# A change to a kernel

A Trainium2 kernel in raw Bass. Each change is traced through the code before it is run; then its result is given, and at the end why.

## The inputs

From the reference program:

~~~python
D_MODEL = 1024
BATCH = 1
SEQ = 128
DEPTH = 4
DEC_BATCH = 1
DEC_SEQ = 128
PAST_LEN = 128
GRID_W = 64
N_MIXERS = 4
N_LAYERS_FOURIER = (DEPTH + 3) // 4
N_LAYERS_NA = (DEPTH + 2) // 4
N_LAYERS_GMLP = (DEPTH + 1) // 4
N_LAYERS_SSD = DEPTH // 4
N_MOD = 6
EPS = 1e-6
NEG_INF = -1e30
FNET_GROUPS = 8
FNET_GROUP_DIM = D_MODEL // FNET_GROUPS
NA_HEADS = 16
NA_HEAD_DIM = D_MODEL // NA_HEADS
NA_WIN_ROWS_MAX = 8
NA_WIN_COLS = 16
NA_COL_BLOCK = 16
NA_COL_BAND = NA_COL_BLOCK + NA_WIN_COLS
CTX_Q_BLOCK = 128
GMLP_CHUNK = 128
GMLP_DFF = 2 * D_MODEL
GMLP_GROUPS = 8
GMLP_GROUP_DIM = GMLP_DFF // GMLP_GROUPS
SSD_D_INNER = 2 * D_MODEL
SSD_HEAD_DIM = 64
SSD_HEADS = SSD_D_INNER // SSD_HEAD_DIM
SSD_GROUPS = 8
SSD_STATE = 128
SSD_CONV = 4
SSD_CHUNK = 128
SSD_CONV_DIM = SSD_D_INNER + 2 * SSD_GROUPS * SSD_STATE
SSD_PROJ = SSD_D_INNER + SSD_CONV_DIM + 2 * SSD_HEADS
MOE_GROUPS = 4
MOE_EXPERTS_PER_GROUP = 4
MOE_EXPERTS = MOE_GROUPS * MOE_EXPERTS_PER_GROUP
~~~

The reference program's inputs, by name, type and shape:

~~~text
x_prompt: float32 [1, 128, 1024]
x_sample: float32 [1, 128, 1024]
cache_k: float32 [1, 1, 16, 128, 64]
cache_v: float32 [1, 1, 16, 128, 64]
state_ssm_fwd: float32 [1, 1, 32, 64, 128]
state_ssm_bwd: float32 [1, 1, 32, 64, 128]
c: float32 [1, 1024]
c_ctx: float32 [1024]
ada_w: float32 [4, 1024, 6144]
ada_b: float32 [4, 6144]
norm1_g: float32 [4, 1024]
norm2_g: float32 [4, 1024]
final_g: float32 [1024]
fnet_w_o: float32 [1, 1024, 1024]
na_w_qkv: float32 [1, 1024, 3072]
na_w_o: float32 [1, 1024, 1024]
na_rpb: float32 [1, 16, 15, 31]
gmlp_w_in: float32 [1, 1024, 4096]
gmlp_g_v: float32 [1, 2048]
gmlp_w_s: float32 [1, 8, 128, 128]
gmlp_b_s: float32 [1, 8, 128]
gmlp_w_out: float32 [1, 2048, 1024]
ssd_w_in: float32 [1, 1024, 6208]
ssd_conv_w: float32 [1, 4, 4096]
ssd_conv_b: float32 [1, 4096]
ssd_a_log: float32 [1, 2, 32]
ssd_dt_bias: float32 [1, 2, 32]
ssd_d_skip: float32 [1, 32]
ssd_g_norm: float32 [1, 2048]
ssd_w_out: float32 [1, 2048, 1024]
moe_w_gr: float32 [4, 1024, 4]
moe_b_gr: float32 [4, 4]
moe_w_er: float32 [4, 1024, 16]
moe_b_er: float32 [4, 16]
moe_w_gate: float32 [4, 16, 1024, 512]
moe_w_up: float32 [4, 16, 1024, 512]
moe_w_down: float32 [4, 16, 512, 1024]
~~~

## The kernel

This version passes the check below. Parts that the changes do not touch are left out, as marked.

~~~python
import numpy as np
import concourse.bass as bass
from concourse import mybir
from contextlib import ExitStack
FP32 = mybir.dt.float32
ALU = mybir.AluOpType
ACT = mybir.ActivationFunctionType
AX = mybir.AxisListType
P = 128
D = 1024
DC = D // P
S = 2
T = S * P
DEPTH = 4
EPS = 1e-6
RING = 4
SLOT_COLS = 512
# ... lines 18 to 20 left out
E = 16
EG = 4
FF = 512
NR = EG + E
GDFF = 2048
SG = 8
HPG = 4
SH = 32
XBC = 4096
# ... lines 30 to 35 stand in the diff
QUARTERS = 4
def ada_names(l, rounds=range(ROUNDS)):
    return [f"A{l}.{r}.{q}" for r in rounds for q in range(QUARTERS)]
# ... lines 39 to 44 left out
    head, after = late_ada(n)
# ... lines 46 to 61 left out
LOADS = [(n, w) for n in range(DEPTH) for w in MIX[n] + MOE]
AT = {nw: k for k, nw in enumerate(LOADS)}
# ... lines 64 to 77 left out
    room, before, use = [None] * len(LOADS), [None] * len(LOADS), [0] * len(LOADS)
    last, uses, entered = {}, [0] * (RING + 3), set()
# ... lines 80 to 98 left out
        last[b] = k
# ... lines 100 to 106 left out
VEC_AT, _n = {}, 0
for _name, _w in VECS:
# ... lines 109 to 115 stand in the diff
    with ctx:
        def sb(name, shape):
            return ctx.enter_context(nc.sbuf_tensor(name, shape, FP32))
        def sem(name):
            return ctx.enter_context(nc.semaphore(name))
        ring = sb("ring", [P, RING, DC * SLOT_COLS])
        hid = sb("hid", [P, S, D])
        xn = sb("xn", [P, S, D])
        at = sb("at", [P, DC, T])
# ... lines 125 to 128 left out
        condp = sb("condT", [P, DC, 32])
        biasT = sb("biasT", [P, 2, P])
        adarow = sb("adarow", [P, SLOT_COLS])
# ... lines 132 to 138 stand in the diff
        outtmp = sb("outtmp", [P, 2, SLOT_COLS])
        rt = sb("rt", [P, 24, S, EG])
        rlog = sb("rlog", [P, S, NR])
        rsel = sb("rsel", [P, S, EG, EG])
        posr = sb("posr", [P, S + 1, E])
        sel16 = sb("sel16", [P, S, E])
# ... lines 145 to 166 left out
        squares = [carve(10240, 1, D), carve(5376, 1, D)]
# ... lines 168 to 172 left out
        ft = carve(1024, DC, T)
# ... lines 174 to 179 left out
        oT = at
# ... lines 181 to 185 left out
        uT = carve(0, 16, T)
# ... lines 187 to 210 left out
        psum = ctx.enter_context(nc.psum_tensor("psum", [P, 8, 512], FP32))
        ps = [psum[:, i, :] for i in range(8)]
        def bank(i, *shape):
            v = ps[i][:, :int(np.prod(shape))]
            if len(shape) == 2:
                v = v.rearrange("p (a b) -> p a b", a=shape[0])
            elif len(shape) == 3:
                v = v.rearrange("p (a b c) -> p a b c", a=shape[0], b=shape[1])
            return v
# ... lines 220 to 222 left out
        def mat(name):
            return mats[:, MAT_AT[name], :]
# ... lines 225 to 233 left out
        slot_done = sem("slot_done")
        vecs_in, mats_in, consts_in = sem("vecs_in"), sem("mats_in"), sem("consts_in")
# ... lines 236 to 241 left out
        turn_mm, mod_ready = sem("turn_mm"), sem("mod_ready")
        finalg_in = sem("finalg_in")
        gsc_ready = sem("gsc_ready")
        gate_saved, gate_in = sem("gate_saved"), sem("gate_in")
# ... lines 246 to 252 stand in the diff
        sel_ready, pos_mm, ov_known = sem("sel_ready"), sem("pos_mm"), sem("ov_known")
        onehot_ready, gt_mm, gt_ev = sem("onehot_ready"), sem("gt_mm"), sem("gt_ev")
# ... lines 255 to 268 left out
        sp_mm, sp_ev = sem("spatial_mm"), sem("gated_ready")
# ... lines 270 to 281 left out
        h0_in = [sem("h0_in_even"), sem("h0_in_odd")]
# ... lines 283 to 289 stand in the diff
            return w[rows0:rows0 + D, cols].rearrange("(c p) n -> p c n", p=P)
# ... lines 291 to 293 left out
        def _(sp):
            def room_free(k):
                n = LOADS[k][0]
                if BEFORE[k] is not None:
                    sp.wait_ge(slot_done, BEFORE[k] + 1)
# ... lines 299 to 311 left out
            def dense_of(n, w):
# ... lines 313 to 320 left out
                src, j = {"Q": (a["na_w_qkv"], j), "I": (a["gmlp_w_in"], j), "X": (a["ssd_w_in"], 4 + j), "Z": (a["ssd_w_in"], j)}[kind]
                return block_of(src[0], 0, slice(j * SLOT_COLS, (j + 1) * SLOT_COLS))
            sp.dma_start(vecs[:, :], a["vecs"]).then_inc(vecs_in, 16)
            for k in ISSUE:
# ... lines 325 to 350 left out
                if w == f"D{LAST}.1":
                    sp.wait_ge(ov_known, n + 1)
                    flag = sp.value_load(ovi[0:1, 0:1], min_val=0, max_val=1)
                    with sp.If(flag > 0):
                        sp.wait_ge(v_go, 1 * n + 1)
                        with sp.Fori(0, E) as e:
                            for q, wn in enumerate(("moe_w_gate", "moe_w_up", "moe_w_down")):
# ... lines 358 to 362 left out
                                for h in range(2):
                                    c = 4 if q < 2 else 2
                                    dst = spill_w[h].rearrange("p (c n) -> p c n", c=c)
                                    src = rows[:, :, c * h:c * h + c, :].rearrange("o p c n -> p (o c) n")
# ... lines 367 to 370 left out
        def _(pool):
            pool.memset(condp[:, :, :], 0.0).then_inc(condp_zero, 1)
            def gate_spread(n, which):
                pool.wait_ge(ada_ev, 3 * n + which + 2)
                for h in range(2):
                    at0 = 64 * which + 32 * h
                    pool.dma_start(gate_rows[n, which][:, h * 512:(h + 1) * 512], gaterow[at0:at0 + S, :]).then_inc(gate_saved, 16)
                pool.wait_ge(gate_saved, 32 * (2 * n + which + 1))
                pool.dma_start(gate[:, which, :, :], gate_rows[n, which].partition_broadcast(P)).then_inc(gate_in, 16)
            for j in range(EG):
# ... lines 381 to 387 stand in the diff
                if n == 0:
                    gate_spread(0, 0)
                    gate_spread(0, 1)
                if l in small_in:
                    if n:
                        pool.wait_ge(h_ready, 8 * n)
# ... lines 394 to 479 left out
        def _(pe):
            def arrive(k):
                pe.wait_ge(full[ROOM[k]], (32 if ROOM[k] == RING + 2 else 16) * (USE[k] + 1))
# ... lines 483 to 487 left out
            def dense_tok(k, s, dst, src=at, c0=0, nk=DC, start=True, stop=True, cols=SLOT_COLS, wc0=0):
                for c in range(nk):
                    last = nc.tensor.matmul(dst, src[:, c0 + c, s * P:(s + 1) * P], slot(k)[:, wc0 + c, 0:cols],
                                            start=(start and c == 0), stop=(stop and c == nk - 1))
                return last
            def y_turned(u):
# ... lines 494 to 497 left out
                for c in range(2):
# ... lines 499 to 519 stand in the diff
                last = dense_tok(k, s, ps[out_bank(n, j, s)][:, :], xbcT, 4 * q, 4, q == 0, q == 3, wc0=4 * (q % 2))
                if s == 0 and q == 3:
                    last.then_inc(o_mm, 1)
                if s and q % 2:
                    last.then_inc(slot_done, 1)
            def ada_slot(n, w):
                l, r, q = (int(x) for x in w[1:].split("."))
                k = AT[n, w]
                arrive(k)
                if q == 0 and 3 * l + r:
                    pe.wait_ge(ada_ev, 3 * l + r)
                for c in range(2):
                    for g in range(4):
                        last = nc.tensor.matmul(ps[7][32 * g:32 * g + 32, :], condp[:, 2 * q + c, :],
                                                slot_rows(k)[:, c, g * SLOT_COLS:(g + 1) * SLOT_COLS],
                                                start=(q == 0 and c == 0), stop=False)
                last.then_inc(slot_done, 1)
                if q == QUARTERS - 1:
                    for m in range(4):
                        for g in range(4):
                            hh, i = divmod(l * NMOD * DC + r * 16 + g * 4 + m, 96)
                            last = nc.tensor.matmul(ps[7][32 * g:32 * g + 32, m * P:(m + 1) * P],
                                                    mats[0:96, MAT_AT["ident"], i:i + 1].to_broadcast([96, 32]),
                                                    biasT[0:96, hh, :], start=False, stop=(m == 3))
                    last.then_inc(ada_mm, 1)
            def ada_turned(l, r):
                pe.wait_ge(ada_ev, 3 * l + r + 1)
                if 3 * l + r:
                    pe.wait_ge(mod_ready, 3 * l + r)
                r0, r1 = ((0, P), (64, P), (0, 64))[r]
                g0, g1 = r0 // 32, r1 // 32
                chosen = mats[r0:r1, MAT_AT["ident"], :].rearrange("p (g i) -> p g i", g=4)[:, g0:g1, 0:S]
                turned = bank(6, NMOD * DC, S)[:, r * 16:(r + 1) * 16, :].rearrange("p (g m) s -> p g m s", g=4)
                for m in range(4):
                    last = nc.tensor.matmul(turned[:, g0:g1, m, :], adarow[r0:r1, m * P:(m + 1) * P], chosen, start=True, stop=True)
                last.then_inc(turn_mm, 1)
            def ada_after(n, j):
                if j in (1, 3):
# ... lines 558 to 575 stand in the diff
                at0 = VEC_AT["ada_b"][0] + 96 * hh
                last = nc.tensor.transpose(bank(5, 2, P)[0:96, hh, :], vecs[:, at0:at0 + 96], mat("ident"))
# ... lines 578 to 580 left out
            for n, l in enumerate(LAYERS):
# ... lines 582 to 590 left out
                if l == 0:
# ... lines 592 to 600 left out
                    def fourier_cols(u):
# ... lines 602 to 604 left out
                        for gi in range(2):
                            dst = bank(2 + u % 2, 2, P)[:, gi, :]
                            src = f1[:, u % 2, :].rearrange("p (g x c) -> p g x c", g=2, x=2)
                            nc.tensor.matmul(dst, src[:, gi, 0, :], mat("seq_c"), start=True, stop=False)
                            last = nc.tensor.matmul(dst, src[:, gi, 1, :], mat("seq_ns"), start=False, stop=True)
                        last.then_inc(f2_mm, 1)
                    for u in range(9):
# ... lines 612 to 615 left out
                        if u % 2 and u < 8:
# ... lines 617 to 623 stand in the diff
                        arrive(k)
                        if j < 4:
                            for mh in range(2):
# ... lines 627 to 631 left out
                                last.then_inc(slot_done if mh else qk_mm, 1)
# ... lines 633 to 642 left out
                            last = nc.tensor.transpose(bank(4 + h, 4, P)[:, c, :], kT[:, 4 * h + c, 0:P], mat("ident"))
# ... lines 644 to 682 left out
                    for i in range(U + 3):
# ... lines 684 to 686 left out
                            prob_transposes(i - 2)
# ... lines 688 to 694 stand in the diff
                        arrive(k)
# ... lines 696 to 708 left out
                    for g in range(SG):
                        if g >= 4:
                            pe.wait_ge(sp_ev, g - 3)
                        else:
                            pe.wait_ge(m_ev, 13 + g)
                        for ci in range(2):
                            for s in range(S):
                                c = 2 * g + ci
# ... lines 717 to 723 stand in the diff
                    for s in range(S):
                        last = dense_tok(k, s, ps[4][:, s * 64:(s + 1) * 64], cols=64)
                    last.then_inc(slot_done, 1)
# ... lines 727 to 770 left out
                        nc.tensor.transpose(ps[0][:, 0:P], xbcT[:, 2 * g, tok], mat("ident"))
                        nc.tensor.transpose(ps[0][:, P:2 * P], xbcT[:, 2 * g + 1, tok], mat("ident"))
                        nc.tensor.transpose(ps[0][:, 2 * P:3 * P], xbcT[:, 16 + g, tok], mat("ident"))
# ... lines 774 to 821 left out
                    pe.wait_ge(y_done, S * SG)
                    y_turned(S * SG - 1)
                    scan_map(n, 0, 1, 2)
# ... lines 825 to 863 stand in the diff
                    for t in range(2):
# ... lines 865 to 873 left out
                        last = nc.tensor.transpose(bank(3, S, P)[:, s, :], onehot_w[:, s, :], mat("ident"))
# ... lines 875 to 901 left out
                        last = nc.tensor.transpose(bank(2, 4, P)[:, c, :], actv[:, 0, c * P:(c + 1) * P], mat("ident"))
# ... lines 903 to 931 left out
                def spilled():
# ... lines 933 to 950 left out
                                last = nc.tensor.transpose(bank(2, 4, P)[:, c, :], actv[:, 0, c * P:(c + 1) * P], mat("ident"))
# ... lines 952 to 961 left out
                    pe.wait_ge(v_added, 33 * n + 2 * E + 1)
# ... lines 963 to 975 stand in the diff
                        gather(x + 1)
                    if x:
                        scatter(x - 1)
                    if x == LAST:
# ... lines 980 to 983 left out
                        with pe.Else():
                            pe.sem_inc(v_gu, 2 * E + 1)
# ... lines 986 to 990 left out
        def _(act):
# ... lines 992 to 997 left out
            def ada_evicted(l, r):
# ... lines 999 to 1003 left out
                elif r == 1:
# ... lines 1005 to 1007 left out
                    A(adarow[64:P, :], ps[7][64:P, :], ACT.Copy).then_inc(ada_ev, 1)
                else:
# ... lines 1010 to 1012 left out
                    A(gaterow[64:P, :], ps[7][64:P, :], ACT.Copy).then_inc(ada_ev, 1)
            def late_evicted(n, j):
                if j == 0:
                    ada_evicted(n, 1)
# ... lines 1017 to 1041 stand in the diff
                    ada_evicted(0, 0)
                norm_scaled(n, 0)
                if l == 0:
                    for u in range(8):
# ... lines 1046 to 1048 left out
                        A(f1[:, u % 2, :], ps[u % 2][:, :], ACT.Copy).then_inc(f1_ev, 1)
                    ada_evicted(0, 1)
                elif l == 1:
# ... lines 1052 to 1064 left out
                    for i in range(U + 2):
                        if i < U:
# ... lines 1067 to 1070 left out
                            for hh in range(2):
                                last = A(prob[:, i % 3, hh * w:(hh + 1) * w], ps[2 * (i % 2) + hh][:, 0:w], ACT.Exp,
                                         bias=nmax[:, i, hh:hh + 1], accum_out=esum[:, i, hh:hh + 1])
# ... lines 1074 to 1104 left out
                else:
# ... lines 1106 to 1143 left out
                    def y_square(s):
# ... lines 1145 to 1147 left out
                        A(at[:, :, :].rearrange("p a b -> p (a b)"), zs[:, s, :], ACT.Square,
                          accum_out=stat[:, 12 + s:13 + s]).then_inc(ysq, 1)
# ... lines 1150 to 1152 left out
                    def y_scaled(u):
                        s, g = divmod(u, SG)
                        act.wait_ge(yt_mm, u + 1)
                        for c in range(2):
                            last = A(xbcT[:, 2 * g + c, s * P:(s + 1) * P], ps[1 + u % 2][:, c * P:(c + 1) * P], ACT.Identity,
                                     scale=gn[:, 2 * g + c:2 * g + c + 1])
                        last.then_inc(yt_ev, 1)
                    for i in range(S * SG + 1):
# ... lines 1161 to 1169 left out
                        if 1 <= i <= SG:
# ... lines 1171 to 1173 left out
                            A(stout[:, (i - 1) % 2, :], ps[4][:, :], ACT.Copy).then_inc(off_ev, 1)
# ... lines 1175 to 1181 left out
                        if i >= 2:
                            y_scaled(i - 2)
# ... lines 1184 to 1201 stand in the diff
                        act.wait_ge(xg_mm, 2 * G + t + 1)
                        A(xg[:, x % 2, 4 * t:4 * t + 4, :], bank(4 + t, 4, P), ACT.Copy).then_inc(xg_ev, 1)
                    act.wait_ge(gt_mm, G + 1)
                    A(ghT[:, x % 3, :], ps[3][:, 0:T], ACT.Copy).then_inc(gt_ev, 1)
                def y_evicted(x):
                    act.wait_ge(slot_done, AT[n, f"D{x}.1"] + 1)
                    A(ysb[:, x % 2, :].rearrange("p (j n) -> p j n", j=2), psum[:, 6:8, :], ACT.Copy).then_inc(y_ev, 1)
                def spilled():
                    with act.Fori(0, E) as e:
                        for s in range(S):
                            act.wait_ge(v_gu, e * 2 + (33 * n + 2))
                            act.wait_ge(v_act, e * 2 + (33 * n + s + 1))
# ... lines 1214 to 1222 stand in the diff
                    A(sgl[:, 0, :], ps[0][:, :], ACT.Silu).then_inc(sg_ready, 1)
                    if x:
# ... lines 1225 to 1228 left out
                    A(actT[:, :, :], bank(2, 4, P), ACT.Copy).then_inc(actT_ev, 1)
# ... lines 1230 to 1242 left out
        def _(dve):
            V = nc.vector
            count = [0]
            def link(ins):
                count[0] += 1
                ins.then_inc(dve_chain, 1)
                dve.wait_ge(dve_chain, count[0])
# ... lines 1250 to 1253 left out
            def root_input(col_in, col_out, width, signal):
                link(V.tensor_scalar(stat[:, col_out:col_out + 1], stat[:, col_in:col_in + 1], 1.0 / width, EPS, ALU.mult, ALU.add))
                V.reciprocal(stat[:, col_out:col_out + 1], stat[:, col_out:col_out + 1]).then_inc(signal, 1)
            def norm_root(t, s):
                dve.wait_ge(sq_done, S * t + s + 1)
                root_input(s, 2 + s, D, var_ready)
            def norm_scale(t, s):
                dve.wait_ge(rstd_ready, S * t + s + 1)
                if t == 2 * len(LAYERS):
                    link(V.tensor_scalar(xn[:, s, :], hid[:, s, :], stat[:, 4 + s:5 + s], None, ALU.mult))
                    dve.wait_ge(finalg_in, 16)
# ... lines 1265 to 1280 stand in the diff
                if r == 0 and l >= 2:
                    dve.wait_ge(at_act, S * 2 * (l - 1))
                cols = (slice(0, 16), slice(24, 32), slice(32, 40))[r]
                V.tensor_copy(modt[:, cols, :], bank(6, NMOD * DC, S)[:, cols, :]).then_inc(mod_ready, 1)
                if r != 1:
                    w = r // 2
                    dve.wait_ge(mod_ready, 3 * l + r + 1)
                    g = vec("g1" if w == 0 else "g2")[:, l * DC:(l + 1) * DC]
                    V.scalar_tensor_tensor(gscs[l % 2][:, w, :, :], modt[:, (3 * w + 1) * DC:(3 * w + 2) * DC, :], 1.0,
                                           g.unsqueeze(2).to_broadcast([P, DC, S]), ALU.add, ALU.mult).then_inc(gsc_ready, 1)
# ... lines 1291 to 1297 stand in the diff
                        dve.wait_ge(o_mm, 2 * n + j + 1)
# ... lines 1299 to 1301 left out
                    if n == 3:
                        dve.wait_ge(yrstd, s + 1)
                        link(V.scalar_tensor_tensor(outtmp[:, i % 2, :], ps[out_bank(n, j, s)][:, :], stat[:, 16 + s:17 + s], gate[:, 0, s, cols],
                                                    ALU.mult, ALU.mult))
# ... lines 1306 to 1311 stand in the diff
                        norm_scale(t, s)
            def first_of_max(vals, m, tmp, onehot, signal=None):
                link(V.tensor_tensor(tmp, vals, m.to_broadcast([P, S, EG]), ALU.is_equal))
# ... lines 1315 to 1321 left out
            def route(n, l):
# ... lines 1323 to 1330 stand in the diff
                first_of_max(gl, one(0), R(3), R(4))
                link(V.tensor_tensor(rsel[:, :, :, :], by_group(rlog[:, :, EG:NR]),
                                     R(4).unsqueeze(3).to_broadcast([P, S, EG, EG]), ALU.mult))
                link(V.tensor_reduce(R(5), rsel[:, :, :, :].rearrange("p s g e -> p s e g"), AX.X, ALU.add))
                link(V.tensor_reduce(one(2), R(5), AX.X, ALU.max))
                V.tensor_tensor(R(6), R(5), one(2).to_broadcast([P, S, EG]), ALU.subtract).then_inc(rexp_in, 1)
# ... lines 1337 to 1343 left out
                V.tensor_tensor(by_group(sel16[:, :, :]), R(4).unsqueeze(3).to_broadcast([P, S, EG, EG]),
                                R(12).unsqueeze(2).to_broadcast([P, S, EG, EG]), ALU.mult).then_inc(sel_ready, 1)
# ... lines 1346 to 1350 left out
                link(V.tensor_tensor(R(13), R(13), one(5).to_broadcast([P, S, EG]), ALU.mult))
                link(V.tensor_tensor(by_group(w16[:, :, :]), R(4).unsqueeze(3).to_broadcast([P, S, EG, EG]),
# ... lines 1353 to 1359 stand in the diff
                link(V.tensor_scalar(spilt[:, 0:E], posr[:, S, :], float(CAP), None, ALU.is_gt))
                link(V.tensor_reduce(spilt[:, E:E + 1], spilt[:, 0:E], AX.X, ALU.max))
                V.tensor_copy(ovi[:, :], spilt[:, E:E + 1]).then_inc(ov_known, 1)
            def build_onehot(n, x):
# ... lines 1364 to 1372 left out
                V.tensor_tensor(heads(onehot_w[:, :, :]), heads(onehot[:, :, :]), of_pair(w16), ALU.mult).then_inc(onehot_ready, 1)
            for n, l in enumerate(LAYERS):
                if n == 0:
                    for s in range(S):
# ... lines 1377 to 1383 stand in the diff
                        dve.wait_ge(f2_mm, u + 1)
                        V.tensor_copy(ft[:, 2 * gp:2 * gp + 2, s * P:(s + 1) * P], bank(2 + u % 2, 2, P)).then_inc(ft_ready, 1)
                    modulation(0, 1)
# ... lines 1387 to 1390 left out
                    link(V.tensor_tensor(rpb, rpb, mat("na_mask").unsqueeze(1).to_broadcast([P, HEADS, P]), ALU.add))
# ... lines 1392 to 1448 left out
                else:
# ... lines 1450 to 1471 left out
                    for u in range(16):
# ... lines 1473 to 1475 left out
                        for tap, (o0, i0, w) in ((0, (2, 0, P - 2)), (1, (1, 0, P - 1)), (3, (0, 1, P - 1))):
                            for m in range(2):
                                c = 2 * u + m
                                x = xbcT[:, c, :].rearrange("p (s t) -> p s t", s=S)
                                src = bank(u % 4, 2, T)[:, m, :].rearrange("p (s t) -> p s t", s=S)
# ... lines 1481 to 1528 left out
                    for i in range(S * SG + 1):
# ... lines 1530 to 1533 left out
                        if i == 14:
# ... lines 1535 to 1546 stand in the diff
                    if PAIRS * n + x:
# ... lines 1548 to 1562 left out
                def spilled():
# ... lines 1564 to 1582 left out
                    dve.wait_ge(v_added, 33 * n + 2 * E + 1)
                dve.wait_ge(gate_in, 16 * (2 * n + 2))
# ... lines 1585 to 1590 stand in the diff
                    if x + 2 < PAIRS:
# ... lines 1592 to 1613 left out
_AS_GIVEN = ["x_prompt", "x_sample", "cache_v", "ada_w", "final_g", "fnet_w_o", "na_w_qkv", "na_w_o",
# ... lines 1615 to 1619 left out
def constant_matrices():
    i = np.arange(P)
    r, c = i[:, None], i[None, :]
    angle = 2 * np.pi * ((r * c) % P) / P
    grid_w, win = 64, 16
    qc, kc = r % grid_w, c % grid_w
# ... lines 1626 to 1632 stand in the diff
def lay_out(x):
    x = {k: np.asarray(v) for k, v in x.items()}
    arrays = {k: np.ascontiguousarray(x[k]) for k in _AS_GIVEN}
# ... lines 1636 to 1638 left out
              "conv_w": columns(x["ssd_conv_w"]), "conv_b": columns(x["ssd_conv_b"])}
# ... lines 1640 to 1646 stand in the diff
    arrays["rpb_band"] = np.ascontiguousarray(x["na_rpb"][0][:, rr, cc].transpose(1, 0, 2))
    arrays["cache_kT"] = np.ascontiguousarray(x["cache_k"][0, 0].reshape(DC, 2, P, HD).transpose(1, 3, 0, 2).reshape(P, DC, P))
    arrays["wsT"] = np.ascontiguousarray(x["gmlp_w_s"][0].transpose(2, 0, 1))
# ... lines 1650 to 1652 left out
def kernel(**inputs):
# ... lines 1654 to 1657 left out
    arrays = {f"in_{k}": v for k, v in given.items()}
# ... lines 1659 to 1663 left out
~~~

## The check

Each version is built for the chip and then run in the instruction-level simulator with its race detector on. The run must end, and the outputs must be finite and agree with the reference within bounds. A version can fail by a data race, a semaphore race, a deadlock, NaN or inf, wrong values, a read of memory that it has not written, or a refusal by the build. The simulator fills memory that was never written with NaN and refuses most reads of bytes that still belong to an earlier tile.

## Change 1, to the kernel above

~~~diff
--- before.py
+++ after.py
@@ -30,6 +30,7 @@
 ARENA = 15616
 LAYERS = (0, 1, 2, 3)
 CAP = 64
+LOGITS = 32
 PAIRS = E // 2
 ROUNDS = 3
 ROUND_COLS = NMOD * D // ROUNDS
@@ -109,7 +110,7 @@
     VEC_AT[_name] = (_n, _w)
     _n += _w
 VEC_COLS = _n
-MATS = ["ident", "ones", "t_le", "t_ge", "t_gt", "t_lt", "dft_c", "dft_s", "seq_c", "seq_ns", "na_mask", "iota"]
+MATS = ["ident", "ones", "t_le", "t_ge", "t_gt", "t_lt", "dft_c", "dft_s", "seq_c", "seq_ns", "na_mask", "iota", "fold"]
 MAT_AT = {m: i for i, m in enumerate(MATS)}
 def build(nc, a, o):
     ctx = ExitStack()
@@ -132,7 +133,8 @@
         gaterow = sb("gaterow", [P, SLOT_COLS])
         modts = [sb(f"modt{i}", [P, NMOD * DC, S]) for i in range(2)]
         gscs = [sb(f"gsc{i}", [P, 2, DC, S]) for i in range(2)]
-        wr = sb("wr", [P, DEPTH, DC, NR])
+        wr = sb("wr", [P, DEPTH, DC, LOGITS])
+        parts = sb("parts", [P, S, P])
         rbias = sb("rbias", [P, DEPTH, NR])
         first = sb("first", [P, EG])
         stat = sb("stat", [P, 32])
@@ -246,7 +248,7 @@
         sq_done, var_ready, rstd_ready, xn_ready = sem("sq_done"), sem("var_ready"), sem("rstd_ready"), sem("xn_ready")
         tr_mm, at_act, at_dve = sem("tr_mm"), sem("at_act"), sem("at_dve")
         o_mm, h_ready = sem("o_mm"), sem("h_ready")
-        route_mm = sem("route_mm")
+        parts_mm, parts_ev, route_mm = sem("parts_mm"), sem("parts_ev"), sem("route_mm")
         rexp = sem("router_exp_ready")
         rexp_in = sem("router_exp_in")
         tok_mm, tok_ev = sem("tok_mm"), sem("tok_ev")
@@ -283,7 +285,7 @@
         ysq, yvar, yrstd, yt_mm, yt_ev = sem("y_sq"), sem("y_var"), sem("y_rstd"), sem("yT_mm"), sem("yT_ready")
         kv_out, fin_ready, fin_out = sem("kv_out"), sem("fin_ready"), sem("fin_out")
         def out_bank(n, j, s):
-            return ((5, 6), (7, 3))[j][s] if n == 3 else (4, 2)[j] + s
+            return (((4, 5), (2, 3)), ((4, 5), (6, 3)), ((4, 5), (6, 3)), ((5, 6), (7, 3)))[n][j][s]
         def row_bank(x, i):
             return {LAST - 1: (4, 5, 0, 1), LAST: (2, 3, 4, 5)}.get(x, (6, 7, 1, 2))[i]
         def block_of(w, rows0, cols):
@@ -381,7 +383,7 @@
                 pool.memset(first[:, j:j + 1], float(EG - j)).then_inc(pool_chain, 1)
             pool.wait_ge(f1_mm, 1)
             pool.dma_start(wr[:, :, :, 0:EG], a["wgr"]).then_inc(consts_in, 16)
-            pool.dma_start(wr[:, :, :, EG:NR], a["wer"]).then_inc(consts_in, 16)
+            pool.dma_start(wr[:, :, :, EG:LOGITS], a["wer"]).then_inc(consts_in, 16)
             pool.dma_start(rbias[:, :, 0:EG], a["moe_b_gr"].partition_broadcast(P)).then_inc(consts_in, 16)
             pool.dma_start(rbias[:, :, EG:NR], a["moe_b_er"].partition_broadcast(P)).then_inc(consts_in, 16)
             for n, l in enumerate(LAYERS):
@@ -499,21 +501,27 @@
                     last = nc.tensor.transpose(ps[1 + u % 2][:, c * P:(c + 1) * P],
                                                zs[:, s, (2 * g + c) * P:(2 * g + c + 1) * P], mat("ident"))
                 last.then_inc(yt_mm, 1)
-            def out_proj(n, src, halves):
+            def first_map():
                 for j in range(2):
-                    for kk in range(halves):
-                        k = AT[n, f"O{j * halves + kk}"]
-                        arrive(k)
-                        if n == 2:
-                            pe.wait_ge(sp_ev, SG // 2 * (kk + 1))
-                        for s in range(S):
-                            last = dense_tok(k, s, ps[out_bank(n, j, s)][:, :], src, kk * DC, DC, kk == 0, kk == halves - 1)
-                            if kk == halves - 1 and s == 0:
-                                last.then_inc(o_mm, 1)
-                        last.then_inc(slot_done, 1)
-                    if n == 0:
-                        for q in (2 * j, 2 * j + 1):
-                            ada_slot(0, f"A0.2.{q}")
+                    k = AT[0, f"O{j}"]
+                    arrive(k)
+                    for s in range(S):
+                        last = dense_tok(k, s, ps[out_bank(0, j, s)][:, :], ft)
+                        if s == 0:
+                            last.then_inc(o_mm, 1)
+                    last.then_inc(slot_done, 1)
+                    for q in (2 * j, 2 * j + 1):
+                        ada_slot(0, f"A0.2.{q}")
+            def map_part(n, s, j, kk, src, halves):
+                k = AT[n, f"O{j * halves + kk}"]
+                arrive(k)
+                if n == 2 and s == 0:
+                    pe.wait_ge(sp_ev, SG // 2 * (kk + 1))
+                last = dense_tok(k, s, ps[out_bank(n, j, s)][:, :], src, kk * DC, DC, kk == 0, kk == halves - 1)
+                if s:
+                    last.then_inc(slot_done, 1)
+                elif kk == halves - 1:
+                    last.then_inc(o_mm, 1)
             def scan_map(n, s, j, q):
                 k = AT[n, f"O{2 * j + q // 2}"]
                 arrive(k)
@@ -558,18 +566,35 @@
                     ada_turned(n, (j + 1) // 2)
                 for w in late_ada(n)[1].get(j, []):
                     ada_slot(n, w)
+            def stream_turned(n, which, s):
+                pe.wait_ge(xn_ready, S * (2 * n + which) + s + 1)
+                for h in range(2):
+                    for c in range(4):
+                        last = nc.tensor.transpose(bank(2 * s + h, 4, P)[:, c, :],
+                                                   xn[:, s, (4 * h + c) * P:(4 * h + c + 1) * P], mat("ident"))
+                    last.then_inc(tr_mm, 1)
             def norm_transposes(n, which):
-                t = 2 * n + which
                 for s in range(S):
-                    pe.wait_ge(xn_ready, S * t + s + 1)
-                    for h in range(2):
-                        for c in range(4):
-                            last = nc.tensor.transpose(bank(2 * s + h, 4, P)[:, c, :],
-                                                       xn[:, s, (4 * h + c) * P:(4 * h + c + 1) * P], mat("ident"))
-                        last.then_inc(tr_mm, 1)
+                    stream_turned(n, which, s)
                     if n and which == 0:
                         for w in late_ada(n)[0][s + 1:s + 2]:
                             ada_slot(n, w)
+            def stream_logits(n, s):
+                pe.wait_ge(at_act, S * (2 * n + 1) + s + 1)
+                pe.wait_ge(at_dve, S * (2 * n + 1) + s + 1)
+                for r in range(2):
+                    for g in range(4):
+                        last = nc.tensor.matmul(ps[4][LOGITS * g:LOGITS * (g + 1), s * P:(s + 1) * P], wr[:, LAYERS[n], 4 * r + g, :],
+                                                at[:, 4 * r + g, s * P:(s + 1) * P], start=(r == 0), stop=(r == 1))
+                last.then_inc(parts_mm, 1)
+            def stream_folded(n, s):
+                pe.wait_ge(parts_ev, S * n + s + 1)
+                nc.tensor.matmul(bank(5, S, NR)[:, s, :], parts[:, s, :], mat("fold")[:, 0:NR], start=True, stop=True).then_inc(route_mm, 1)
+            def stream_tokens(n, s):
+                for h in range(2):
+                    for c in range(4):
+                        last = nc.tensor.transpose(bank(2 * s + h, 4, P)[:, c, :], at[:, 4 * h + c, s * P:(s + 1) * P], mat("ident"))
+                    last.then_inc(tok_mm, 1)
             pe.wait_ge(vecs_in, 16)
             pe.wait_ge(mats_in, 16)
             for hh in range(2):
@@ -617,7 +642,7 @@
                             ada_slot(0, f"A0.1.{u // 2}")
                     ada_turned(0, 1)
                     pe.wait_ge(ft_ready, 8)
-                    out_proj(n, ft, 1)
+                    first_map()
                 elif l == 1:
                     for j in range(6):
                         k = AT[n, f"Q{j}"]
@@ -688,7 +713,11 @@
                         if i >= 3:
                             weighted_values(i - 3)
                     pe.wait_ge(ot_ready, U)
-                    out_proj(n, oT, 1)
+                    map_part(n, 0, 0, 0, oT, 1)
+                    map_part(n, 0, 1, 0, oT, 1)
+                    map_part(n, 1, 0, 0, oT, 1)
+                    stream_turned(n, 1, 0)
+                    map_part(n, 1, 1, 0, oT, 1)
                 elif l == 2:
                     for i, j in enumerate(V_FIRST):
                         k = AT[n, f"I{j}"]
@@ -717,7 +746,14 @@
                                 last = nc.tensor.matmul(bank(g % 4, 2, T)[:, ci, s * P:(s + 1) * P],
                                                         vg[:, s, c * P:(c + 1) * P], wsT[:, g, :], start=True, stop=True)
                         last.then_inc(sp_mm, 1)
-                    out_proj(n, uT, 2)
+                    for kk in range(2):
+                        for j in range(2):
+                            map_part(n, 0, j, kk, uT, 2)
+                    for j in range(2):
+                        if j:
+                            stream_turned(n, 1, 0)
+                        for kk in range(2):
+                            map_part(n, 1, j, kk, uT, 2)
                 else:
                     k = AT[n, "DT"]
                     arrive(k)
@@ -825,39 +861,41 @@
                     scan_map(n, 0, 1, 3)
                     pe.wait_ge(yt_ev, S * SG)
                     for j in range(2):
+                        if j:
+                            stream_turned(n, 1, 0)
                         for q in range(4):
                             scan_map(n, 1, j, q)
-                if 0 < n < 3:
+                if n == 0:
+                    norm_transposes(n, 1)
+                    ada_turned(0, 2)
+                    pe.wait_ge(consts_in, 16 * 4)
+                    stream_logits(n, 0)
+                    stream_logits(n, 1)
+                    stream_folded(n, 0)
+                    stream_folded(n, 1)
+                    stream_tokens(n, 0)
+                    stream_tokens(n, 1)
                     for q in range(3):
-                        ada_slot(n, f"A{n + 1}.0.{q}")
-                norm_transposes(n, 1)
-                if n == 0:
-                    ada_turned(0, 2)
-                pe.wait_ge(at_act, S * (2 * n + 2))
-                pe.wait_ge(at_dve, S * (2 * n + 2))
-                if n == 0:
-                    pe.wait_ge(consts_in, 16 * 4)
-                for s in range(S):
-                    for c in range(DC):
-                        last = nc.tensor.matmul(bank(4, S, NR)[:, s, :], at[:, c, s * P:(s + 1) * P], wr[:, l, c, :],
-                                                start=(c == 0), stop=(c == DC - 1))
-                last.then_inc(route_mm, 1)
-                for s in range(S):
-                    for h in range(2):
-                        for c in range(4):
-                            last = nc.tensor.transpose(bank(2 * s + h, 4, P)[:, c, :], at[:, 4 * h + c, s * P:(s + 1) * P], mat("ident"))
-                        last.then_inc(tok_mm, 1)
-                if n < 3:
-                    for q in range(0 if n == 0 else 3, QUARTERS):
-                        ada_slot(n, f"A{n + 1}.0.{q}")
+                        ada_slot(n, f"A1.0.{q}")
+                else:
+                    stream_logits(n, 0)
+                    if n < 3:
+                        for q in range(2):
+                            ada_slot(n, f"A{n + 1}.0.{q}")
+                    stream_folded(n, 0)
+                    stream_turned(n, 1, 1)
+                    stream_tokens(n, 0)
+                    stream_logits(n, 1)
+                    stream_folded(n, 1)
+                    stream_tokens(n, 1)
+                    if n < 3:
+                        ada_slot(n, f"A{n + 1}.0.2")
                 pe.wait_ge(sel_ready, n + 1)
-                nc.tensor.matmul(bank(5, S + 1, E)[:, 0, :], mat("t_lt"), sel16[:, 0, :], start=True, stop=True)
-                nc.tensor.matmul(bank(5, S + 1, E)[:, 1, :], mat("t_lt"), sel16[:, 1, :], start=True, stop=False)
-                nc.tensor.matmul(bank(5, S + 1, E)[:, 1, :], mat("ones"), sel16[:, 0, :], start=False, stop=True)
-                nc.tensor.matmul(bank(5, S + 1, E)[:, 2, :], mat("ones"), sel16[:, 0, :], start=True, stop=False)
-                nc.tensor.matmul(bank(5, S + 1, E)[:, 2, :], mat("ones"), sel16[:, 1, :], start=False, stop=True).then_inc(pos_mm, 1)
-                if n < 3:
-                    ada_turned(n + 1, 0)
+                nc.tensor.matmul(bank(4, S + 1, E)[:, 0, :], mat("t_lt"), sel16[:, 0, :], start=True, stop=True)
+                nc.tensor.matmul(bank(4, S + 1, E)[:, 1, :], mat("t_lt"), sel16[:, 1, :], start=True, stop=False)
+                nc.tensor.matmul(bank(4, S + 1, E)[:, 1, :], mat("ones"), sel16[:, 0, :], start=False, stop=True)
+                nc.tensor.matmul(bank(4, S + 1, E)[:, 2, :], mat("ones"), sel16[:, 0, :], start=True, stop=False)
+                nc.tensor.matmul(bank(4, S + 1, E)[:, 2, :], mat("ones"), sel16[:, 1, :], start=False, stop=True).then_inc(pos_mm, 1)
                 def gather(x):
                     G = PAIRS * n + x
                     pe.wait_ge(onehot_ready, G + 1)
@@ -963,13 +1001,17 @@
                 pe.wait_ge(tok_ev, 4 * (n + 1))
                 gather(0)
                 if n < 3:
-                    pe.wait_ge(mod_ready, 3 * (n + 1) + 1)
+                    ada_slot(n, f"A{n + 1}.0.3")
                 for x in range(PAIRS):
                     gate_product(x)
                     up_product(x)
                     if x:
+                        if x == 1 and n < 3:
+                            pe.wait_ge(mod_ready, 3 * (n + 1) + 1)
                         down_product(x - 1)
                     else:
+                        if n < 3:
+                            ada_turned(n + 1, 0)
                         gather(1)
                     act_transposes(x)
                     if 0 < x < LAST:
@@ -1017,25 +1059,34 @@
                 elif j == 2:
                     ada_evicted(n, 2)
             act.wait_ge(x_in, 32)
+            def stream_stats(n, which, s):
+                t = 2 * n + which
+                if t:
+                    act.wait_ge(h_ready, 8 * n + ((2 if n else 3, 4)[s] if which else (-2, 0)[s]))
+                if s or t:
+                    act.wait_ge(sq_done, S * t + s)
+                A(squares[which if n else 1][:, 0, :], hid[:, s, :], ACT.Square, accum_out=stat[:, s:s + 1]).then_inc(sq_done, 1)
+                act.wait_ge(var_ready, S * t + s + 1)
+                A(stat[:, 4 + s:5 + s], stat[:, 2 + s:3 + s], ACT.Sqrt).then_inc(rstd_ready, 1)
             def norm_stats(n, which):
-                t = 2 * n + which
                 for s in range(S):
-                    if t:
-                        act.wait_ge(h_ready, 8 * n + ((2 if n == 3 else 3, 4)[s] if which else (-2, 0)[s]))
-                    if s or t:
-                        act.wait_ge(sq_done, S * t + s)
-                    A(squares[which if n else 1][:, 0, :], hid[:, s, :], ACT.Square, accum_out=stat[:, s:s + 1]).then_inc(sq_done, 1)
-                    act.wait_ge(var_ready, S * t + s + 1)
-                    A(stat[:, 4 + s:5 + s], stat[:, 2 + s:3 + s], ACT.Sqrt).then_inc(rstd_ready, 1)
-            def norm_scaled(n, which):
+                    stream_stats(n, which, s)
+            def stream_scaled(n, which, s):
                 t = 2 * n + which
                 act.wait_ge(gsc_ready, 2 * n + which + 1)
+                act.wait_ge(tr_mm, 4 * t + 2 * s + 1)
+                for c in range(4):
+                    last = A(at[:, c, s * P:(s + 1) * P], bank(2 * s, 4, P)[:, c, :], ACT.Identity,
+                             scale=gscs[n % 2][:, which, c, s:s + 1], bias=modts[n % 2][:, 3 * which * DC + c, s:s + 1])
+                last.then_inc(at_act, 1)
+            def norm_scaled(n, which):
                 for s in range(S):
-                    act.wait_ge(tr_mm, 4 * t + 2 * s + 1)
-                    for c in range(4):
-                        last = A(at[:, c, s * P:(s + 1) * P], bank(2 * s, 4, P)[:, c, :], ACT.Identity,
-                                 scale=gscs[n % 2][:, which, c, s:s + 1], bias=modts[n % 2][:, 3 * which * DC + c, s:s + 1])
-                    last.then_inc(at_act, 1)
+                    stream_scaled(n, which, s)
+            def stream_tokens(n, s):
+                for h in range(2):
+                    act.wait_ge(tok_mm, 4 * n + 2 * s + h + 1)
+                    A(xn[:, s, :].rearrange("p (c q) -> p q c", c=DC)[:, h * 64:(h + 1) * 64, :],
+                      ps[2 * s + h].rearrange("p (q c) -> p q c", c=DC), ACT.Copy).then_inc(tok_ev, 1)
             for n, l in enumerate(LAYERS):
                 norm_stats(n, 0)
                 if n == 0:
@@ -1184,18 +1235,21 @@
                     y_scaled(S * SG - 1)
                     y_square(1)
                     y_root(1)
-                norm_stats(n, 1)
                 if n == 0:
+                    norm_stats(n, 1)
                     ada_evicted(0, 2)
-                norm_scaled(n, 1)
+                    norm_scaled(n, 1)
+                else:
+                    for s in range(S):
+                        stream_stats(n, 1, s)
+                        stream_scaled(n, 1, s)
+                    stream_tokens(n, 0)
                 for r in range(2):
                     act.wait_ge(rexp_in, 2 * n + r + 1)
                     A(rt[:, 2 + 5 * r, :, :], rt[:, 1 + 5 * r, :, :], ACT.Exp).then_inc(rexp, 1)
-                for s in range(S):
-                    for h in range(2):
-                        act.wait_ge(tok_mm, 4 * n + 2 * s + h + 1)
-                        A(xn[:, s, :].rearrange("p (c q) -> p q c", c=DC)[:, h * 64:(h + 1) * 64, :],
-                          ps[2 * s + h].rearrange("p (q c) -> p q c", c=DC), ACT.Copy).then_inc(tok_ev, 1)
+                if n == 0:
+                    stream_tokens(n, 0)
+                stream_tokens(n, 1)
                 def gathered(x):
                     G = PAIRS * n + x
                     for t in range(2):
@@ -1214,9 +1268,9 @@
                             A(sgl[:, 0, :], ps[s][:, :], ACT.Silu).then_inc(v_sg, 1)
                             act.wait_ge(v_t, e * 2 + (33 * n + s + 2))
                             A(vactT[:, :, :], bank(2, 4, P), ACT.Copy).then_inc(v_t_ev, 1)
+                gathered(0)
                 if n < 3:
                     ada_evicted(n + 1, 0)
-                gathered(0)
                 for x in range(PAIRS):
                     act.wait_ge(slot_done, AT[n, f"G{x}.1"] + 1)
                     act.wait_ge(act_ready, PAIRS * n + x)
@@ -1265,16 +1319,18 @@
                     V.tensor_tensor(xn[:, s, :], xn[:, s, :], finalg[:, 0, :], ALU.mult).then_inc(fin_ready, 1)
                 else:
                     V.tensor_scalar(xn[:, s, :], hid[:, s, :], stat[:, 4 + s:5 + s], None, ALU.mult).then_inc(xn_ready, 1)
-            def modulate(n, which):
+            def stream_modulated(n, which, s):
                 t = 2 * n + which
                 dve.wait_ge(gsc_ready, t + 1)
-                for s in range(S):
-                    dve.wait_ge(tr_mm, 4 * t + 2 * s + 2)
-                    for c in range(4, DC):
-                        last = V.tensor_scalar(at[:, c, s * P:(s + 1) * P], bank(2 * s + 1, 4, P)[:, c - 4, :],
-                                               gscs[n % 2][:, which, c, s:s + 1], modts[n % 2][:, 3 * which * DC + c, s:s + 1],
-                                               ALU.mult, ALU.add)
-                    last.then_inc(at_dve, 1)
+                dve.wait_ge(tr_mm, 4 * t + 2 * s + 2)
+                for c in range(4, DC):
+                    last = V.tensor_scalar(at[:, c, s * P:(s + 1) * P], bank(2 * s + 1, 4, P)[:, c - 4, :],
+                                           gscs[n % 2][:, which, c, s:s + 1], modts[n % 2][:, 3 * which * DC + c, s:s + 1],
+                                           ALU.mult, ALU.add)
+                last.then_inc(at_dve, 1)
+            def parts_copied(n, s):
+                dve.wait_ge(parts_mm, S * n + (s + 1 if n else S))
+                V.tensor_copy(parts[:, s, :], ps[4][:, s * P:(s + 1) * P]).then_inc(parts_ev, 1)
             def modulation(l, r):
                 modt = modts[l % 2]
                 dve.wait_ge(turn_mm, 3 * l + r + 1)
@@ -1291,7 +1347,7 @@
             def add_mixer(n, k_last):
                 t = 2 * n + 1
                 for i in range(2 * S):
-                    s, j = divmod(i, 2) if n == 3 else (i % 2, i // 2)
+                    s, j = divmod(i, 2) if n else (i % 2, i // 2)
                     if s:
                         dve.wait_ge(slot_done, k_last[j] + 1)
                     else:
@@ -1306,6 +1362,10 @@
                     else:
                         link(V.tensor_tensor(outtmp[:, i % 2, :], ps[out_bank(n, j, s)][:, :], gate[:, 0, s, cols], ALU.mult))
                     V.tensor_tensor(hid[:, s, cols], hid[:, s, cols], outtmp[:, i % 2, :], ALU.add).then_inc(h_ready, 1)
+                    if n and i == 2:
+                        stream_modulated(n, 1, 0)
+                    if n and i == 3:
+                        parts_copied(n, 0)
                     if j == 1:
                         norm_root(t, s)
                         dve.wait_ge(h_ready, 8 * n + i + 1)
@@ -1323,8 +1383,8 @@
                 R = lambda q: rt[:, q, :, :]
                 one = lambda q: rt[:, 16 + q, :, 0:1]
                 by_group = lambda v: v.rearrange("p s (g e) -> p s g e", g=EG)
-                dve.wait_ge(route_mm, n + 1)
-                link(V.tensor_tensor(rlog[:, :, :], bank(4, S, NR), rbias[:, l, :].unsqueeze(1).to_broadcast([P, S, NR]), ALU.add))
+                dve.wait_ge(route_mm, S * (n + 1))
+                link(V.tensor_tensor(rlog[:, :, :], bank(5, S, NR), rbias[:, l, :].unsqueeze(1).to_broadcast([P, S, NR]), ALU.add))
                 gl = rlog[:, :, 0:EG]
                 link(V.tensor_reduce(one(0), gl, AX.X, ALU.max))
                 V.tensor_tensor(R(1), gl, one(0).to_broadcast([P, S, EG]), ALU.subtract).then_inc(rexp_in, 1)
@@ -1353,7 +1413,7 @@
                                      R(13).unsqueeze(2).to_broadcast([P, S, EG, EG]), ALU.mult))
                 dve.wait_ge(sel_ready, n + 1)
                 dve.wait_ge(pos_mm, n + 1)
-                link(V.tensor_copy(posr[:, :, :], bank(5, S + 1, E)))
+                link(V.tensor_copy(posr[:, :, :], bank(4, S + 1, E)))
                 link(V.scalar_tensor_tensor(place[:, :, :], posr[:, 0:S, :], 1.0, sel16[:, :, :], ALU.add, ALU.mult))
             def spill_known(n):
                 link(V.scalar_tensor_tensor(wspill[:, :, :], place[:, :, :], float(CAP), w16[:, :, :], ALU.is_gt, ALU.mult))
@@ -1377,7 +1437,8 @@
                         norm_root(0, s)
                         norm_scale(0, s)
                     modulation(0, 0)
-                modulate(n, 0)
+                for s in range(S):
+                    stream_modulated(n, 0, s)
                 if l == 0:
                     for u in range(8):
                         s, gp = divmod(u, 4)
@@ -1535,12 +1596,15 @@
                             y_root_input(0)
                     y_root_input(1)
                     add_mixer(n, [AT[n, "O1"], AT[n, "O3"]])
-                modulate(n, 1)
+                if n == 0:
+                    stream_modulated(n, 1, 0)
+                stream_modulated(n, 1, 1)
+                if n == 0:
+                    parts_copied(n, 0)
+                parts_copied(n, 1)
                 route(n, l)
                 build_onehot(n, 0)
                 spill_known(n)
-                if n < 3:
-                    modulation(n + 1, 0)
                 def activated(x):
                     dve.wait_ge(sg_ready, PAIRS * n + x + 1)
                     dve.wait_ge(slot_done, AT[n, f"U{x}.1"] + 1)
@@ -1585,6 +1649,8 @@
                 build_onehot(n, 1)
                 for x in range(PAIRS):
                     activated(x)
+                    if x == 0 and n < 3:
+                        modulation(n + 1, 0)
                     if x:
                         for i in range(4):
                             add_rows(x - 1, i)
@@ -1626,7 +1692,7 @@
     w0 = np.clip(qc - win // 2, 0, grid_w - win)
     m = {"iota": c + 0 * r, "ident": r == c, "ones": r >= 0 * c, "t_le": r <= c, "t_ge": r >= c, "t_gt": r > c, "t_lt": r < c,
          "dft_c": np.cos(angle), "dft_s": np.sin(angle), "seq_c": np.cos(angle) / P, "seq_ns": -np.sin(angle) / P,
-         "na_mask": np.where((kc >= w0) & (kc < w0 + win), 0.0, -1e30)}
+         "na_mask": np.where((kc >= w0) & (kc < w0 + win), 0.0, -1e30), "fold": r % LOGITS == c}
     return np.ascontiguousarray(np.stack([np.broadcast_to(m[k], (P, P)).astype(np.float32) for k in MATS], 1))
 def columns(x):
     return np.asarray(x).reshape(-1, P).T
@@ -1640,7 +1706,8 @@
     arrays["vecs"] = np.ascontiguousarray(np.concatenate([packed[k] for k, _ in VECS], 1))
     arrays["mats"] = constant_matrices()
     arrays["wgr"] = np.ascontiguousarray(x["moe_w_gr"].reshape(DEPTH, DC, P, EG).transpose(2, 0, 1, 3))
-    arrays["wer"] = np.ascontiguousarray(x["moe_w_er"].reshape(DEPTH, DC, P, E).transpose(2, 0, 1, 3))
+    arrays["wer"] = np.concatenate([x["moe_w_er"].reshape(DEPTH, DC, P, E).transpose(2, 0, 1, 3),
+                                    np.zeros((P, DEPTH, DC, LOGITS - NR), np.float32)], 3)
     i = np.arange(P)
     rr = (i[None, :] // 64) - (i[:, None] // 64) + 7
     cc = np.clip((i[None, :] % 64) - (i[:, None] % 64), -15, 15) + 15
~~~

### Trace

1. Inventory of the hunks.
   - `LOGITS = 32`, matrix `fold`, `wr` widened 20→32, `parts` [P,2,128], sems `parts_mm` and `parts_ev`.
   - `out_bank`: layers 1 and 2 use 4,5 / 6,3 (before 4,5 / 2,3); layers 0 and 3 keep theirs.
   - Pool: `wer` DMA fills columns 4:32.
   - PE: `out_proj` becomes `first_map` and `map_part`; new `stream_turned`, `stream_logits`, `stream_folded`, `stream_tokens`. Row 0's transposes move between maps. Positions go to bank 4, logits to bank 5. Ada slots and `ada_turned(n+1,0)` move later.
   - ACT: statistics, scaling and token copies split by stream; `gathered(0)` precedes `ada_evicted(n+1,0)`.
   - DVE: `add_mixer` stream-major for n≥1, with modulation and `parts_copied` inside; `modulation(n+1,0)` after `activated(0)`.
   - Host: `fold`, padded `wer`.

2. Arithmetic of the logits. `stream_logits` writes `ps[4][32g:32g+32, s*128:...]` from `wr[:, l, 4r+g, :]` (128×32) and `at[:, 4r+g, tok]` (128×128): output 32×128, chunks g and 4+g. r=0 starts each quadrant and r=1 adds. The Trainium skill's PSUM page says start clears the bits of bank × quadrant. Does g=1 clear g=0's bits? No, its quadrant differs. Does s=1 harm s=0? It clears bits only, and s=0's sum is finished. The fold gives out[tok,c] = sum over rows with r%32==c, c<20: four partials, the full logit. Columns 20..31 come from zeros, so they are finite. `LOGITS-NR`=12 and 16+12=28 matches `EG:LOGITS`. The right sum.

3. Who writes before reading. `wr` is covered by columns 0:4 and 4:32, and `consts_in` ≥ 64 stands before the first `stream_logits`. `parts` is a full 128-partition copy before `parts_ev`. `fold` is in `MATS`; the `mats` allocation is left out, though the host stack follows `MATS`.

4. Counts. Layer 1: t=3. DVE i=0 (s0,j0) waits `o_mm` ≥3, i=1 (s0,j1) ≥4; PE's `map_part(1,0,0,..)` and `(1,0,1,..)` give those. i=2 waits O0's `slot_done`, i=3 O1's. ACT waits `h_ready` 8+2 for s=0 and 8+4 for s=1: both after that stream's j=1. Layer 0 keeps the old order and waits 3, 4. Layer 3 already had 2.

5. Does `slot_done` stay in load order for layer 2? s=0 goes kk outer, giving O0,O2,O1,O3, without increments; s=1 goes j outer, kk inner: O0,O1,O2,O3. Increments follow the names. Four slots must be resident at once, and RING=4; layer 3's `scan_map` holds the same four. The room and issue computation is left out. Ada slots 0,1,2,3 keep their order with no other slot use between, then G0.

6. Cycle hunt, layer 1. DVE i=1 makes xn stream 0; PE after `map_part(1,1,0)` transposes it (`xn_ready` 7) while DVE i=2 needs only O0. DVE's `stream_modulated(1,1,0)` needs `tr_mm` 14, given by those transposes. DVE then adds i=3 after O1, increments `h_ready` to 12, and waits `parts_mm` ≥3. PE's `stream_logits(1,0)` needs `at_act` 7 and `at_dve` 7; ACT's scaling of stream 0 comes before its wait for `h_ready` 12. DVE proceeds to `norm_root` of s=1, and PE to `stream_folded` and `stream_turned(1,1,1)`. ACT's `stream_tokens(1,0)` follows its scaling of stream 1, so it blocks nobody. No cycle, provided `modulation(n,2)` precedes `add_mixer`; those DVE lines are left out.

7. Is `at` overwritten while it is `oT` in layer 1? Scaling of stream 0 writes columns 0:128; `map_part(1,1,1)` reads 128:256. The s=0 maps precede the transposes, and the TensorE page says matmuls complete in program order, so `tr_mm` covers those reads. Stream 1's writes need `tr_mm` 15 and 16, after all maps. In layer 3, `y_square(1)` writes `at` as scratch; the DVE waits for its result in `y_root_input(1)` (which runs ahead of `add_mixer`), an assumption about the wait in that helper, partly unseen.

8. ACT's Square now runs on `squares[1]` (5376..6400) while PE still maps s=1. `uT` spans 0..4096, so they are disjoint. `oT` is `at`. Earlier arena readers on PE precede the maps.

9. Banks. Bank 4: map output read at i=0; logits await `at_dve` raised after i=2. Bank 5 (j0,s1) is read at i=2, before the fold. Bank 6 (j1,s0) is read at i=1. Bank 3 is read at i=3, before `xn_ready` for s=1 lets `stream_turned(n,1,1)` write 2 and 3. `stream_logits(n,1)` rewrites bank 4 only after `stream_folded(n,0)` waited for `parts_ev`. In layer 0 both logits go first, but `parts_copied` waits for 2. Tokens of stream 0 enter 0,1 after both scaling halves were awaited.

10. Can `map_part(n,0,1,..)` in bank 6 overwrite a turned modulation not yet copied? The PE waits `ot_ready` or `sp_ev` first; whether the DVE's copy is ahead of them is in left-out lines. Round 2 is turned early in the projection loop, and the DVE needs `gsc_ready` for `stream_modulated` anyway. No fault is shown.

11. Positions in bank 4: `sel_ready` follows both parts copies. `gather(0)` writes 4 and 5 after `onehot_ready`, which follows the copy of `posr`, and after the bank 5 logits were read.

12. Moved ada work. Bank 7's open group spans positions and `gather(0)`, which use 3, 4, 5. ACT's `gathered(0)` needs only `gather(0)`, then `ada_evicted` needs slot 3, issued next. PE's `ada_turned(n+1,0)` awaits `ada_ev`; bank 6 is free. `down_product(0)` takes banks 6 and 7 at x=1, after the `mod_ready` wait. DVE's `activated(0)` needs gate and up products, both before `ada_turned`. `act_transposes(0)` comes later. No loop.

13. `parts` reuse: `route(n-1)` waited for `route_mm` 2n, so the fold's reads are over. `xn` stream 0 is rewritten by ACT after `tok_mm`, later on PE than its transpose.

14. Space grows 1536+1024+512 bytes; the total cannot be formed from the printed lines.

15. Weighing: nothing printed fails. The riskiest access is writing `at` stream 0 under the running layer 1 map, closed by disjoint columns and `act.wait_ge(tr_mm, 4 * t + 2 * s + 1)`. Residual doubt lies in bank 6's prior reader and the unseen DVE order. The forecast is a pass.

Verdict before the run: it passes the check (chance of passing: 82 in 100).

### Result

The version passed the check.

## Why change 1 passed

A near version failed with a data race:

~~~text
PsumBankConflict: PSUM bank conflict (core 0): PE WRITE(psum) and the earlier DVE READ(psum) both use PSUM bank 4, partitions 0-31, and nothing orders them: the earlier instruction is DVE instruction #50 and engine PE is only synchronized with DVE instructions through #49.
Prior Instruction I-9068 : DVE TensorCopy wait:S[parts_mm]>=1 out=[dt.float32@parts_set:[[256, 128], [1, 128]]] in=[dt.float32@psum_set+2048:[[4096, 128], [1, 128]]]  update:S[parts_ev]++1
[cut]
~~~

From that version to this one:

~~~diff
--- before.py
+++ after.py
@@ -1330,5 +1330,5 @@
                 last.then_inc(at_dve, 1)
             def parts_copied(n, s):
-                dve.wait_ge(parts_mm, S * n + s + 1)
+                dve.wait_ge(parts_mm, S * n + (s + 1 if n else S))
                 V.tensor_copy(parts[:, s, :], ps[4][:, s * P:(s + 1) * P]).then_inc(parts_ev, 1)
             def modulation(l, r):
~~~

The most fragile place is bank 4, where the two streams' partial logits share one bank and differ only in columns. In layer 0 the PE issues `stream_logits(n, 0)` and `stream_logits(n, 1)` back to back, with no wait on `parts_ev` between them. A DVE copy of stream 0 must therefore hold off until both are done. `dve.wait_ge(parts_mm, S * n + (s + 1 if n else S))` does this: for n=0 both copies wait for 2.

The near version waited `S * n + s + 1`, which is 1 for n=0, s=0. The message shows that copy, `wait:S[parts_mm]>=1`, as DVE instruction #50. The conflicting PE write in bank 4, partitions 0-31, is synchronized only through #49. The printed part of the message does not name the PE instruction. By the code it is a g = 0 matmul of stream 1's logits: only those write bank 4, partitions 0-31, between the matmuls that the copy awaits and the PE's next wait on `parts_ev`. Disjoint columns do not help. The Trainium skill's PSUM page sets the rule by bank × 32-partition quadrant, and the message reports the same granularity.

For n≥1 both forms give 2n+s+1. There `stream_folded(n, 0)` holds the PE at `parts_ev` 2n+1 before `stream_logits(n, 1)` writes bank 4 again, so waiting for stream 0's logits alone suffices.

The trace in hindsight. The forecast was right. Step 9 decided it: "In layer 0 both logits go first, but `parts_copied` waits for 2." Recounted, that is `S * 0 + S` = 2, while layer 1's stream 0 waits 3 behind the `parts_ev` gate. Step 15 ranked the write of `at` under the running map as riskiest; the near run shows the bank 4 wait was at least as delicate. Steps 5, 6, 7 and 10 leaned on left-out lines: slot room and issue order, the DVE's modulation order, the wait in `y_root_input`, and bank 6's earlier reader. The pass settles these for the checker, as it does step 14's unformed space total; a run on a chip was not made.

To carry over. When two streams' results share one PSUM bank and quadrant, check in each issue order that the copy of the first waits for every write issued before the PE's next wait on that copy, even where the columns are disjoint. A special-cased first layer needs its own count.
